# A change to a kernel

A Trainium2 kernel in raw Bass. Each change is traced through the code before it is run; then its result is given, and at the end why.

## The inputs

From the reference program:

~~~python
D_MODEL = 1024
BATCH = 1
SEQ = 512
DEPTH = 2
CONF_WIDTH = 512
CONF_KERNEL = 31
SC_WIDTH = 512
SC_KERNEL = 3
MLA_HEADS = 8
QK_NOPE = 64
QK_ROPE = 32
V_HEAD = 64
Q_LORA = 384
KV_LORA = 256
MLA_WIDTH = MLA_HEADS * V_HEAD
ROPE_THETA = 10000.0
Q_BLOCK = 128
N_BRANCH = 3
LN_EPS = 1e-5
RMS_EPS = 1e-6
DEEPNORM_ALPHA = (2 * DEPTH) ** 0.25
DEEPNORM_BETA = (8 * DEPTH) ** -0.25
ADA_SCALE = 0.5
IN_SIZES = (2 * CONF_WIDTH, CONF_WIDTH, 3 * SC_WIDTH, SC_WIDTH, Q_LORA, KV_LORA, QK_ROPE, MLA_WIDTH, N_BRANCH * D_MODEL)
D_IN = 2 * CONF_WIDTH + CONF_WIDTH + 3 * SC_WIDTH + SC_WIDTH + Q_LORA + KV_LORA + QK_ROPE + MLA_WIDTH + N_BRANCH * D_MODEL
CTX_LEN = 256
GRID_W = 64
N_MIXERS = 2
EXPAND = 2
D_INNER = EXPAND * D_MODEL
MLSTM_HEADS = 4
MLSTM_HEAD_DIM = D_INNER // MLSTM_HEADS
CHUNK = 64
CONV_K = 3
FOURIER_GROUPS = 8
FOURIER_GROUP_DIM = D_INNER // FOURIER_GROUPS
N_MLSTM_LAYERS = (DEPTH + 1) // 2
N_FOURIER_LAYERS = DEPTH // 2
EPS = 1e-6
H = MLSTM_HEADS
def setup_inputs(seed=0):
    out = dict(first_inputs(seed))
    for name, value in second_inputs(seed + 1).items():
        if name != "x":
            out[name + "_2"] = value
    return out
def setup_inputs(seed=0):
    import zlib
    import numpy as np
    out = dict(_drawn_inputs(seed))
    spreads = {}
    factors = {'b_ada': 8.0,
     'conv_a_w': 2.808,
     'conv_a_b': 8.0,
     'ln_a_g': 8.0,
     'ln_a_b': 8.0,
     'q_norm_g': 8.0,
     'kv_norm_g': 8.0,
     'w_uq': 8.0,
     'w_ukv': 4.372,
     'w_c_out': 4.558,
     'm_conv_b_2': 3.446,
     'm_b_i_2': 8.0}
    for name, (base, spread) in spreads.items():
        noise = np.random.default_rng([zlib.crc32(name.encode()), seed]).standard_normal(out[name].shape)
        drawn = base * np.exp(spread * noise) if base else spread * noise
        out[name] = __import__('jax').numpy.asarray(drawn.astype(out[name].dtype))
    for name, factor in factors.items():
        out[name] = (out[name] * factor).astype(out[name].dtype)
    return out
~~~

## The kernel

This version passes the check below. Parts that the changes do not touch are left out, as marked.

~~~python
from contextlib import ExitStack
import numpy as np
import concourse.bass as bass
from concourse import mybir
F32 = mybir.dt.float32
F32R = mybir.dt.float32r
I32 = mybir.dt.int32
ACT = mybir.ActivationFunctionType
ALU = mybir.AluOpType
AX = mybir.AxisListType.X
D = 1024
KT = D // 128
S = 512
L1 = 2
# ... lines 15 to 19 left out
ALPHA = (2 * L1) ** 0.25
# ... lines 21 to 44 left out
BASE_A = L1 * PER_LAYER
# ... lines 46 to 52 left out
for _l in range(L1):
# ... lines 54 to 80 left out
def program(nc, io, known):
    ctx = ExitStack()
    with ctx:
# ... lines 84 to 91 left out
        R_H, R_U, R_W = 0, 16 * KB, 48 * KB
# ... lines 93 to 96 left out
        uH, uL = at(R_U, [128, KT, S], F32R), at(R_U + 16 * KB, [128, KT, S], F32R)
# ... lines 98 to 123 left out
        tmp = [at(R_T + T * i, [128, S]) for i in range(5)]
# ... lines 125 to 156 left out
        banks = [ctx.enter_context(nc.psum_tensor(f"bank{i}", [128, 512], F32)) for i in range(8)]
        x_park = nc.dram_tensor("x_park", [KT, 128, S], F32, kind="Internal").ap()
        pe_done, act_done, dve_done = sem("pe_done"), sem("act_done"), sem("dve_done")
# ... lines 160 to 272 left out
        P, A, Dn = cp.when, ca.when, cd.when
# ... lines 274 to 302 left out
        ADA_ORDER = [list(dict.fromkeys(stream_tile(l, g, which, tile) for which, g, tile, _, _ in ADA_PRODUCTS[l])) for l in range(L1)]
        ADA_TILE = [[ADA_ORDER[l].index(stream_tile(l, g, which, tile)) for which, g, tile, _, _ in ADA_PRODUCTS[l]] for l in range(L1)]
        ADA_DONE = [[max(m for m, t in enumerate(tiles) if t == k) for k in range(len(order))] for tiles, order in zip(ADA_TILE, ADA_ORDER)]
        ADA_BEFORE = (0, len(ADA_ORDER[0]))
        UKV_BLOCKS = [B_UKV(l) + k for l in range(L1) for k in range(2)]
        def by_head(raw): return raw[:].rearrange("p (h t c) -> p h t c", h=HEADS, t=2)
        @block.sync
        def _(sp):
# ... lines 311 to 358 left out
            for l in range(L1):
# ... lines 360 to 377 left out
        def _(pool):
# ... lines 379 to 409 left out
            for l in range(L1):
# ... lines 411 to 440 left out
        def _(act):
# ... lines 442 to 516 left out
            for l in range(L1):
# ... lines 518 to 620 left out
                def units(step, middle):
                    if step == 0:
                        middle()
# ... lines 624 to 630 left out
                    middle()
# ... lines 632 to 727 left out
                for q in range(4):
                    for n in range(6 if q else 0):
                        merge_gate(2 * q + n // 3, n % 3)
                        if l == L1 - 1 and q == 1:
# ... lines 732 to 742 left out
                for j in range(KT):
# ... lines 744 to 749 left out
                    if l < L1 - 1:
# ... lines 751 to 762 left out
                if l < L1 - 1:
# ... lines 764 to 769 left out
                if l == L1 - 1:
# ... lines 771 to 774 left out
            for j in range(KT):
                act.wait_ge(dve_done, Dn(L1 - 1, "x_norm", j))
                if j >= 3:
                    act.wait_ge(pe_done, P("n0", "sq", j - 3))
                act.activation(sq_t[j % 3][:], x[:, j, :], ACT.Square, bias=V("ln_b", L1 - 1, j)).then_inc(act_done, a("n0", "sq", j))
            norm_std(S, KT, ("n0",), bank=5)
            split_to(AB["gates", 0] + 1 + RING)
            for j in range(KT // 2):
                layer_out(L1 - 1, j)
            for j in range(KT):
                norm_high(uH, j, S, ada[:, 2, j:j + 1], ("n0",))
                if j + KT // 2 < KT:
                    layer_out(L1 - 1, j + KT // 2)
            def xm_out(h, c, middle=None):
# ... lines 789 to 801 left out
                if middle:
                    middle()
# ... lines 804 to 1110 left out
        def _(dve):
# ... lines 1112 to 1172 left out
            def scaled_vectors():
                for l in range(L1):
# ... lines 1175 to 1204 left out
            def first_low(j):
# ... lines 1206 to 1211 left out
                low(uL[:, j, :], tmp[U_TMP[j % 3]][:], uH[:, j, :], 0, "uL", j)
# ... lines 1213 to 1229 left out
            def norm_recip(cols, label, tmp=tmp):
                wa(*label, "std")
                if cols == S:
                    dve.reciprocal(tmp[2][:, 0:S // 4], tmp[2][:, 0:S // 4]).then_inc(dve_done, d(*label, "rstd"))
                    wp(*label, "spread")
# ... lines 1235 to 1237 left out
            def norm_parts(tiles, hi, lo, js, cols, shift, label, tmp=tmp, ready=None, rstd=None):
                def low_part(j):
                    wa(*label, "uH", j)
                    dve.scalar_tensor_tensor(lo[:, j, :], tmp[3 + j % 2][:, 0:cols], shift(j), hi[:, j, :].bitcast(F32),
                                             ALU.add, ALU.subtract).then_inc(dve_done, d(*label, "uL", j))
                for j in js:
                    if j >= 2:
                        wd(*label, "uL", j - 2)
# ... lines 1246 to 1292 left out
            for l in range(L1):
# ... lines 1294 to 1303 left out
                for j in range(KT + 1 if l else 0):
                    if j < KT:
                        if j >= 3:
                            wd(l, "uL", j - 3)
                        dve.scalar_tensor_tensor(tmp[U_TMP[j % 3]][:], x[:, j, :], scale1[:, 0, j:j + 1], banks[6][:], ALU.mult, ALU.mult)\
                            .then_inc(dve_done, d(l, "u", j))
                    if j:
                        wa(l, "uH", j - 1)
                        dve.scalar_tensor_tensor(uL[:, j - 1, :], tmp[U_TMP[(j - 1) % 3]][:], scale1[:, 1, j - 1:j], uH[:, j - 1, :].bitcast(F32),
                                                 ALU.add, ALU.subtract).then_inc(dve_done, d(l, "uL", j - 1))
# ... lines 1314 to 1319 left out
                wp(l, "q", "spread")
# ... lines 1321 to 1398 left out
                def units(step, middle):
                    if step == 0:
                        middle()
# ... lines 1402 to 1408 left out
                    middle()
# ... lines 1410 to 1474 left out
                wp(l, "a", "spread")
# ... lines 1476 to 1516 left out
                if l + 1 < L1:
# ... lines 1518 to 1521 left out
                for j in range(KT):
# ... lines 1523 to 1531 left out
                    if l == L1 - 1 and j == 4:
                        norm_scales(3, 0)
                        norm_recip(CTX, ("nc",), ctx_tmp)
                    if l == L1 - 1 and j == 1:
                        clear_gates()
                    if l == L1 - 1 and j in (5, 6):
# ... lines 1538 to 1542 left out
                if l == L1 - 1:
# ... lines 1544 to 1546 left out
                if l == L1 - 1:
                    frames()
                wp(l, "x", "spread")
            for j in range(KT):
                x_norm(L1 - 1, j)
# ... lines 1552 to 1554 left out
            norm_parts(x, uH, uL, range(KT), S, lambda j: ada[:, 2, j:j + 1], ("n0",), ready=lambda j: (L1 - 1, "y", j), rstd=banks[5])
# ... lines 1556 to 1809 left out
            norm_parts(x, uH, uL, range(KT), S, lambda j: ada[:, 4, j:j + 1], ("n1",), rstd=banks[3])
# ... lines 1811 to 1877 left out
        def _(pe):
# ... lines 1879 to 1885 left out
            def chunk(out, tiles, label, ends=(), middle=None):
                for n, (b, s, xh, xl) in enumerate(tiles):
                    if n == len(tiles) // 2 and middle:
                        middle()
# ... lines 1890 to 1892 left out
                    mm = product(out, wh, wl, xh, xl, n == 0, n == len(tiles) - 1)
                    if b in ends and n + 1 < len(tiles) and tiles[n + 1][0] != b:
                        mm.then_inc(pe_done, p("block", b))
                mm.then_inc(pe_done, p(*label))
                if tiles[-1][0] in ends:
                    cp.also("block", tiles[-1][0])
                for b in ends:
                    if b in [PER_LAYER * l + ADA_FOLD for l in range(L1)]:
                        fold_quarters(b // PER_LAYER)
            def u_chunk(bank, b, label, middle=None):
                chunk(bank[:], [(b, k, uH[:, k, :], uL[:, k, :]) for k in range(KT)], label, (b,), middle)
            def key_rope_chunk(l, middle):
                b = B_KR(l)
                pe.wait_ge(weights_lo, b + 1)
                for k in range(KT):
                    if k == KT // 2 and middle:
                        middle()
                    both = hi_of(b)[:, k * 128:(k + 1) * 128]
                    pe.matmul(banks[7][:], both, uH[:, k, :], start=(k == 0), stop=False)
                    mm = pe.matmul(banks[7][:], both, uL[:, k, :], start=False, stop=(k == KT - 1))
                mm.then_inc(pe_done, p(l, "k_rope"))
                cp.also("block", b)
            def first_chunks(out, b, labels, ready, xh=uH, xl=uL):
                for k in range(KT):
                    pe.wait_ge(dve_done, ready(k))
                    for n, bank in enumerate(out):
                        if k == 0:
                            pe.wait_ge(weights_lo, b + n + 1)
                        wh, wl = w_at(b + n, k)
                        mm = product(bank[:], wh, wl, xh[:, k, :], xl[:, k, :], k == 0, k == KT - 1)
                        if k == KT - 1:
                            mm.then_inc(pe_done, p(*labels[n]))
                            cp.also("block", b + n)
            def first_four(banks, labels):
                def step(k, n):
                    pe.wait_ge(dve_done, Dn(0, "uL", k))
                    if k == 0:
                        pe.wait_ge(weights_lo, n + 1)
                    mm = product(banks[n][:], *w_at(n, k), uH[:, k, :], uL[:, k, :], k == 0, k == KT - 1)
                    if k == KT - 1:
                        mm.then_inc(pe_done, p(*labels[n]))
                        cp.also("block", n)
                def steps(*pairs):
                    for k, n in pairs:
                        step(k, n)
                stay_busy(14)
                first_rows_of(0)
                stay_busy(2)
                first_columns(0)
                stay_busy(8)
                steps((0, 0), (0, 1), (1, 0), (1, 1))
                first_rows_of(1)
                steps((0, 2))
                first_columns(1)
                steps((1, 2), (2, 0), (2, 1), (2, 2), (3, 0), (3, 1), (3, 2))
                first_rows_of(2)
                steps((0, 3))
                first_columns(2)
                steps((1, 3), (2, 3), (3, 3), *((4, n) for n in range(4)), (5, 0))
                first_rows_of(3)
                steps((5, 1))
                first_columns(3)
                steps((5, 2), (5, 3), *((k, n) for k in (6, 7) for n in range(4)))
            def fold_quarters(l):
                pe.wait_ge(dve_done, Dn("ada_quarters", l))
                n = 16 * (11, 13)[l]
                pe.matmul(banks[7][:, 0:n], fold[:], ada_quarters[:, 0:n], start=True, stop=True).then_inc(ada_taken, 1)
            def sum_rows(bank, tile, n, j, label):
                pe.matmul(bank[:], ones[:], tile, start=(j == 0), stop=(j == n - 1)).then_inc(pe_done, p(*label))
            def sum_quarters(bank, tile, first, last, label):
                for j in range(4):
                    mm = pe.matmul(bank[32 * j:32 * j + 32, 0:128], ones[:, 0:32], tile[:, 128 * j:128 * (j + 1)], start=first, stop=last)
                mm.then_inc(pe_done, p(*label))
            def spread(bank, quarters, label):
                pe.wait_ge(dve_done, Dn(*label, "rstd"))
                for j in range(4):
                    row = ident[:, 32 * j:32 * j + 1].to_broadcast([128, 32])
                    for m in range(4):
                        mm = pe.matmul(bank[32 * m:32 * (m + 1), 128 * j:128 * (j + 1)], row, quarters[:, 0:128], start=True, stop=True)
                mm.then_inc(pe_done, p(*label, "spread"))
# ... lines 1973 to 1985 stand in the diff
                    pe.wait_ge(act_done, A(*label, "sq", j))
                    if tmp is sq_t:
                        sum_quarters(banks[bank], sq_t[j % 3], j == 0, j == KT - 1, (*label, "sq", j))
                        continue
                    tile = tmp[j % 2]
                    pe.matmul(banks[bank][:, 0:cols], ones[:], tile[:, 0:cols], start=(j == 0), stop=(j == KT - 1))\
                        .then_inc(pe_done, p(*label, "sq", j))
            def sums_of_two(label, total, square):
                pe.wait_ge(dve_done, Dn(*label, "added", KT - 2))
                sum_quarters(banks[3], total, True, False, (*label, "sq_first"))
                pe.wait_ge(act_done, A(*label, "sq", KT - 1))
                sum_quarters(banks[3], square, False, True, (*label, "sq", KT - 1))
            def first_rows_of(g):
                if g:
                    pe.wait_ge(dve_done, Dn("first_out", g - 1))
                for k in range(KT):
                    if k % 4 == 0:
                        pe.wait_ge(shift_landed[g][k // 4], 16)
                        pe.wait_ge(scale_landed[g][k // 4], 16)
                    for j in range(4):
                        tile = ada_first[g][(SHIFT, SCALE)[j // 2]][k // 4][:, k % 4, 128 * (j % 2):128 * (j % 2 + 1)]
                        mm = pe.matmul(banks[7][32 * j:32 * j + 32, 0:128], c_act[:, k, 0:1].to_broadcast([128, 32]), tile,
                                       start=(k == 0), stop=(k == KT - 1))
                mm.then_inc(pe_done, p("first_rows", g))
            def first_columns(g):
                if g == 0:
                    pe.wait_ge(ident_landed, 16)
                pe.wait_ge(dve_done, Dn("first_rows", g))
                pe.transpose(banks[7][:, 128:256], first_rows[g][:], ident[:]).then_inc(pe_done, p("first_columns", g))
            def stay_busy(n):
                for _ in range(n):
                    pe.matmul(banks[5][:, 0:128], ones[:], ones[:], start=True, stop=True)
            pe.wait_ge(dve_done, Dn("c_act"))
            for l in range(L1):
                if l:
                    keep_busy(5, 1)
                    spread(banks[6], tmp[2], (l - 1, "x"))
                    keep_busy(5, 2)
                turn = lambda: spread(banks[2], tmp[2], (l, "q"))
                if l:
                    first_chunks(banks[0:2], B_QL(l), [(l, "q_lat", j) for j in range(2)], lambda k: Dn(l, "uL", k))
                    u_chunk(banks[4], B_QL(l) + 2, (l, "q_lat", 2))
                    u_chunk(banks[3], B_KVL(l), (l, "kv_lat", 0))
                else:
                    first_four([banks[0], banks[1], banks[4], banks[3]], [*((l, "q_lat", j) for j in range(3)), (l, "kv_lat", 0)])
                    u_chunk(banks[6], B_KVL(l) + 1, (l, "kv_lat", 1))
                for j in range(3):
                    pe.wait_ge(act_done, A(l, "q_lat_sq", j))
                    sum_quarters(banks[2], tmp[U_TMP[j]], j == 0, j == 2, (l, "q_sq", j))
                if l:
                    u_chunk(banks[6], B_KVL(l) + 1, (l, "kv_lat", 1), turn)
                key_rope_chunk(l, None if l else turn)
                pe.wait_ge(act_done, A(l, "q_std"))
                for j in range(2):
                    pe.wait_ge(act_done, A(l, "kv_lat_sq", j))
                    if j == 0:
                        pe.wait_ge(dve_done, Dn(l, "qn", 2))
                    sum_rows(banks[2], tmp[j % 2][:], 2, j, (l, "kv_sq", j))
                for k in range(3):
                    pe.wait_ge(dve_done, Dn(l, "qnL", k))
                    if k == 0:
                        pe.wait_ge(weights_lo, B_UQ(l) + 1)
                    mm = product(banks[Q_BANK[0]][:], *w_at(B_UQ(l), k), qnH[:, k, :], qnL[:, k, :], k == 0, k == 2)
                mm.then_inc(pe_done, p(l, "q", 0))
                for h in range(1, HEADS):
                    if h >= 4:
                        pe.wait_ge(act_done, A(l, "q", h - 4))
                        pe.wait_ge(dve_done, Dn(l, "q_pe", h - 4))
                    tiles = [(B_UQ(l) + (3 * h + k) // 8, (3 * h + k) % 8, qnH[:, k, :], qnL[:, k, :]) for k in range(3)]
                    ends = [B_UQ(l) + i for i in range(3) if 3 * h <= 8 * i + 7 < 3 * h + 3]
                    chunk(banks[Q_BANK[h % 4]][:], tiles, (l, "q", h), ends)
                pe.wait_ge(dve_done, Dn(l, "knL", 1))
                b = B_UKV(l)
                for n in range(HEADS // 2):
                    if n == 0:
                        pe.wait_ge(dve_done, Dn(l, "k_rope"))
                    if n >= 2:
                        pe.wait_ge(act_done, A(l, "k", 2 * n - 3))
                    chunk(banks[KV_BANK[n % 2]][:], [(b + k, n, knH[:, k, :], knL[:, k, :]) for k in range(2)], (l, "k", n))
                for t in range(4):
# ... lines 2066 to 2106 left out
                def units(step, middle):
                    if step == 0:
                        middle()
# ... lines 2110 to 2113 left out
                    middle()
# ... lines 2115 to 2125 left out
                    units(2 * j, mid)
                    def mid(j=j):
                        pe.wait_ge(dve_done, Dn(l, "a", j - 1) if j else Dn(l, "q_pe", 7))
                        u_chunk(banks[1], B_A(l) + 2 * j + 1, (l, "a1", j))
                    units(2 * j + 1, mid)
                for j in range(NA):
                    for k, name in enumerate(("xb", "gc", "gb", "bg")):
                        def mid(j=j, k=k, name=name):
                            if name == "xb":
                                if j:
                                    pe.wait_ge(dve_done, Dn(l, "bc", j - 1))
                                else:
                                    pe.wait_ge(act_done, A(l, "a2", NA - 1))
                            if name == "gc":
                                pe.wait_ge(dve_done, Dn(l, "bsilu", j - 1) if j else Dn(l, "a", NA - 1))
                            if name == "gb":
                                pe.wait_ge(act_done, A(l, "xb", j))
                            if name == "bg":
                                pe.wait_ge(dve_done, Dn(l, "bp", j))
                            u_chunk(banks[k % 2], B_B(l) + 4 * j + k, (l, name, j))
                        units(8 + 4 * j + k, mid)
                for j in range(NA):
                    def mid(j=j):
                        if j >= 2:
                            pe.wait_ge(dve_done, Dn(l, "ag", j - 2))
                        else:
                            pe.wait_ge(dve_done, Dn(l, ("bc", "bsilu")[j], NA - 1))
                        u_chunk(banks[j % 2], B_AG(l) + j, (l, "ag", j))
                    units(24 + j, mid)
                for j in range(NA):
                    def mid(j=j):
                        pe.wait_ge(dve_done, Dn(l, "csilu", j - 2) if j >= 2 else Dn(l, "ag", 2 + j))
                        u_chunk(banks[j % 2], B_CG(l) + j, (l, "cg", j))
                    units(28 + j, mid)
                def merge(jj, k, middle=None):
                    n = 3 * jj + k
                    b = B_Y(l) + 9 * (jj // 2) + 3 * (jj % 2) + k
                    pe.wait_ge(*((act_done, A(l, "mg", *divmod(n - 2, 3))) if n >= 2 else (dve_done, Dn(l, "csilu", 2 + n))))
                    u_chunk(banks[n % 2], b, (l, "mg", jj, k), middle)
                for j in range(NA):
                    if j == 2:
                        turn_unit(31)
                    pe.wait_ge(dve_done, Dn(l, "tap", j, TAPS_A - 1))
                    sum_rows(banks[7], a_acc[:, j, :], NA, j, (l, "a_mean_", j))
                cp.also(l, "a_mean")
                pv_pair(15)
                merge(0, 0)
                for j in range(NA):
                    pe.wait_ge(act_done, A(l, "a_sq", j))
                    if j == 0:
                        pe.wait_ge(act_done, A(l, "exp", 30))
                    sum_quarters(banks[3], a_sq_t[j], j == 0, j == NA - 1, (l, "a_sq", j))
                merge(0, 1, lambda: spread(banks[3], tmp[2], (l, "a")))
                for q in range(4):
                    for c in range(2):
                        for k in range(3):
                            if q or c or k > 1:
                                merge(2 * q + c, k)
                    for c in range(2):
                        jj = 2 * q + c
                        for k in range(3):
                            n = 3 * jj + k
                            if n == 0:
                                pe.wait_ge(dve_done, Dn(l, "aL", NA - 1))
                                pe.wait_ge(dve_done, Dn(l, "a_cent", NA - 1))
                                pe.wait_ge(act_done, A(l, "a_std"))
                                pe.wait_ge(act_done, A(l, "probs_t", 31))
                                pe.wait_ge(act_done, A(l, "o", 15))
                            if n >= 5:
                                pe.wait_ge(dve_done, Dn(l, "gy", *divmod(n - 5, 3)))
                            b, half = B_Y(l) + 9 * q + 6 + (3 * c + k) // 2, (3 * c + k) % 2
                            xh, xl = ((aH, aL), (bH, bL), (cH, cL))[k]
                            chunk(banks[2 + n % 5][:], [(b, 4 * half + i, xh[:, i, :], xl[:, i, :]) for i in range(NA)],
                                  (l, "yb", jj, k), (b,) if half else ())
                pe.wait_ge(act_done, A(l, "mg", KT - 1, 2))
                first_chunks(banks[0:2], B_O(l), [(l, "wo", j) for j in range(2)], lambda k: Dn(l, "mL", k), mH, mL)
                for j in range(2, KT):
                    pe.wait_ge(dve_done, Dn(l, "r", j - 2))
                    chunk(banks[j % 2][:], [(B_O(l) + j, k, mH[:, k, :], mL[:, k, :]) for k in range(KT)], (l, "wo", j), (B_O(l) + j,))
                    if l == L1 - 1 and 2 <= j <= 4:
# ... lines 2206 to 2213 stand in the diff
            def pair(b, slots, lat, con, bank_pair, label, free, end, middle=None):
                latents, context = bank_pair
                for f in free:
                    pe.wait_ge(*f)
                pe.wait_ge(weights_lo, b + 1)
                for n, s in enumerate(slots):
                    if n == len(slots) // 2 and middle:
                        middle()
                    wh, wl = w_at(b, s)
                    first, last = n == 0, n == len(slots) - 1
                    product(banks[latents][:], wh, wl, *lat(n), first, last)
                    mm = product(banks[context][:, 0:CTX], wh, wl, *con(n), first, last)
                mm.then_inc(pe_done, p(*label))
                if end:
                    cp.also("block", b)
            def gate(kt, lat, con, label, free):
                for f in free:
                    pe.wait_ge(*f)
                h, last = label[1], label == ("gate_k", MH - 1, NC - 1)
                w = gate_w[h % 2][:, kt, :]
                for n in range(2):
                    pe.matmul(banks[7][0:GATE_ROWS, :], w, lat[n], start=False, stop=(last and n == 1))
                    mm = pe.matmul(banks[6][0:GATE_ROWS, 0:CTX], w, con[n], start=False, stop=(last and n == 1))
                mm.then_inc(pe_done, p(*label))
            def start_gates():
                pe.wait_ge(dve_done, Dn("gate_zero"))
                pe.wait_ge(dve_done, Dn(L1 - 1, "x_norm", KT - 1))
                pe.matmul(banks[7][:], gate_zero[:], vec[0:32, 0:512], start=True, stop=False)
                pe.matmul(banks[6][:, 0:CTX], gate_zero[:], vec[0:32, 0:CTX], start=True, stop=False)
            def xm(h, c, middle=None):
                if h == 0:
                    free = [(act_done, A("xm", 0, 0))] if c == 3 else []
                elif h == 1 and c < 3:
                    free = [(act_done, A("xm", *((0, 2), (0, 1), (1, 0))[c]))]
                elif c == 0:
                    free = [(act_done, A("xm", h - 1, 3))]
                elif c == 1 and h > 1:
                    free = [(dve_done, Dn("qcL", h - 1, 2))]
                elif c == 3 and h == 1:
                    free = [(dve_done, Dn("qcL", 0, 2))]
                else:
                    free = [(act_done, A("xm", h, c - 1))]
                pair(AB["x", h, c], range(KT), lambda k: (uH[:, k, :], uL[:, k, :]), lambda k: (cH2[:, k, :], cL2[:, k, :]),
                     X_BANK(h, c), ("xm", h, c), free, True, middle)
            def gate_x(h, c):
                pe.wait_ge(act_done, A("xm", h, c))
                if c == 0:
                    pe.wait_ge(dve_done, Dn("gate_w", h))
                for bank, first, n in ((banks[7], CTX, S // 2), (banks[6], 0, CTX // 2)):
                    for half in range(2):
                        part = xm_f[c % 2][:, first + n * half:first + n * (half + 1)]
                        for k in range(2):
                            row = 64 * half + 32 * k
                            mm = pe.matmul(bank[row:row + 8, n * half:n * (half + 1)], gate_v[h % 2][:, c, 8 * k:8 * k + 8], part, start=False, stop=False)
                mm.then_inc(pe_done, p("gate_x", h, c))
            def gates_of_two(h, c):
                gate_x(h, c)
                gate_x(h, c + 1)
            def gate_q(h, e):
                gate(GQ + e, (qH[:, e, :], qL[:, e, :]), (qcH[:], qcL[:]), ("gate_q", h, e), [(dve_done, Dn("qcL", h, e))])
            def gate_k(h, e):
                gate(GK + e, (kH[:, e, CTX:], kL[:, e, CTX:]), (kH[:, e, 0:CTX], kL[:, e, 0:CTX]), ("gate_k", h, e),
                     [(dve_done, Dn("kL", h, e, 1))])
            def projected(name, h, e, free):
                xcl = lambda k: (xcH[:, k, CTX:], xcL[:, k, CTX:])
# ... lines 2279 to 2286 stand in the diff
            keep_busy(7, 1)
            start_gates()
            for k in range(KT):
                pe.wait_ge(dve_done, Dn("n0", "uL", k))
                for c in range(2):
                    mm = product(banks[c][:], *w_at(AB["x", 0, c], k), uH[:, k, :], uL[:, k, :], k == 0, k == KT - 1)
                    if k == KT - 1:
                        mm.then_inc(pe_done, p("xm", 0, c))
                        cp.also("block", AB["x", 0, c])
            for c in (2, 3):
                xm(0, c, None if c == 3 else lambda: gates_of_two(0, 0))
            for h in range(MH):
                more = h + 1 < MH
                if more:
                    xm(h + 1, 0, lambda: gates_of_two(h, 2))
                    if h == 0:
                        xm(1, 1)
                        xm(1, 2, lambda: gates_of_two(1, 0))
                else:
                    gates_of_two(h, 2)
                b = AB["q", h, 0]
                for k in range(NC):
                    pe.wait_ge(*((xc_low, NC * h + k if h else k + 1) if h or k < 3 else (dve_done, Dn("last_low"))))
                    for e in range(3 if h else 2):
                        if k == 0:
                            pe.wait_ge(weights_lo, b + e // 2 + 1)
                            if e == 0:
                                pe.wait_ge(act_done, A("s", h - 1, 3) if h else A("xm", 0, 3))
                            elif e == 1:
                                pe.wait_ge(act_done, A("s", h - 1, 2) if h else A("xm", 1, 1))
                            else:
                                pe.wait_ge(act_done, A("xm", h + 1, 0) if more else A("xm", h, 3))
                        latents, context = QUERY_BANK[e]
                        w = w_at(b + e // 2, 4 * (e % 2) + k)
                        product(banks[latents][:], *w, xcH[:, k, CTX:], xcL[:, k, CTX:], k == 0, k == NC - 1)
                        mm = product(banks[context][:, 0:CTX], *w, xcH[:, k, 0:CTX], xcL[:, k, 0:CTX], k == 0, k == NC - 1)
                        if k == NC - 1:
                            mm.then_inc(pe_done, p("q", h, e))
                            if e == 1:
                                cp.also("block", b)
                if h == 0:
                    projected("q", 0, 2, [(act_done, A("xm", 1, 2))])
                gate_q(h, 0)
                gate_q(h, 1)
                projected("q", h, 3, [(dve_done, Dn("qcL", h, 0))])
                gate_q(h, 2)
                if more and h:
                    xm(h + 1, 1)
                for e in range(NC):
                    projected("k", h, e, [(dve_done, (Dn("qcL", h, 1), Dn("qcL", h, 3), Dn("kL", h, 0, 1), Dn("kL", h, 1, 1))[e])])
                    if e == 0:
                        gate_q(h, NC - 1)
                    else:
                        gate_k(h, e - 1)
                if more:
                    xm(h + 1, 2 if h else 3, (lambda: gates_of_two(h + 1, 0)) if h else None)
                gate_k(h, NC - 1)
                for i in range(4):
                    latents, context = S_BANK[i % 2]
                    if i >= 2:
                        pe.wait_ge(act_done, A("s", h, i - 2))
                    for k in range(NC):
                        qh, ql = qH[:, k, 128 * i:128 * (i + 1)], qL[:, k, 128 * i:128 * (i + 1)]
                        product(banks[latents][:], qh, ql, kH[:, k, CTX:], kL[:, k, CTX:], k == 0, k == NC - 1)
                        mm = product(banks[context][:, 0:CTX], qh, ql, kH[:, k, 0:CTX], kL[:, k, 0:CTX], k == 0, k == NC - 1)
                    mm.then_inc(pe_done, p("scores", h, i))
                    if more and h and i == 0:
                        xm(h + 1, 3)
            def o_chunk(h, i):
                if h or i:
                    pe.wait_ge(*((act_done, A("o", h, i - 1)) if i else (dve_done, Dn("x2", h - 1, 4))))
                else:
                    pe.wait_ge(act_done, A("s", MH - 1, 3))
                u_chunk(banks[0], B_Z(h) + 2 * i, ("o", h, i))
            def z_chunk(h, i):
                if h or i:
                    pe.wait_ge(dve_done, Dn("z_gate", h, i - 1) if i else Dn("x2", h - 1, 5))
                u_chunk(banks[1], B_Z(h) + 2 * i + 1, ("z", h, i))
            o_chunk(0, 0)
            pe.wait_ge(dve_done, Dn("g_G"))
# ... lines 2367 to 2461 left out
            spread(banks[3], tmp[2], ("n1",))
# ... lines 2463 to 2498 left out
            first_chunks(banks[0:2], B_FU(0), [("fu", 0, c) for c in range(2)], lambda k: Dn("n1", "uL", k))
# ... lines 2500 to 2530 left out
            spread(banks[3], f_rstd, ("nf",))
# ... lines 2532 to 2574 left out
def vectors_of(g):
# ... lines 2576 to 2581 left out
    for l in range(L1):
# ... lines 2583 to 2658 left out
def layout(inputs):
    g = {k: np.asarray(v) for k, v in inputs.items()}
    vectors = vectors_of(g)
    blocks = [b for l in range(L1) for b in layer_blocks(g, l)]
# ... lines 2663 to 2691 left out
~~~

## The check

Each version is built for the chip and then run in the instruction-level simulator with its race detector on. The run must end, and the outputs must be finite and agree with the reference within bounds. A version can fail by a data race, a semaphore race, a deadlock, NaN or inf, wrong values, a read of memory that it has not written, or a refusal by the build. The simulator fills memory that was never written with NaN and refuses most reads of bytes that still belong to an earlier tile.

## Change 1, to the kernel above

~~~diff
--- before.py
+++ after.py
@@ -1973,13 +1973,11 @@
             def keep_busy(bank, n):
                 for _ in range(n):
                     pe.matmul(banks[bank][:], ones[:], vec[:, 0:512], start=True, stop=True)
-            def context_tile(c, middle=None):
+            def context_tile(c, ks):
                 b = AB["x", 0, c]
-                pe.wait_ge(dve_done, Dn("nc", "uL", KT - 1))
                 pe.wait_ge(weights_lo, b + 1)
-                for k in range(KT):
-                    if k == KT // 2 and middle:
-                        middle()
+                for k in ks:
+                    pe.wait_ge(dve_done, Dn("nc", "uL", k))
                     product(banks[2 + c][:, 0:CTX], *w_at(b, k), cH2[:, k, :], cL2[:, k, :], k == 0, k == KT - 1)
             def norm_sums(js, cols, label, tmp=tmp, bank=3):
                 for j in js:
@@ -2206,8 +2204,10 @@
                         norm_sums(range(3 * j - 6, min(3 * j - 3, KT)), CTX, ("nc",), ctx_tmp, 4)
                 pe.wait_ge(dve_done, Dn(l, "r_sum", KT - 2))
                 sum_rows(banks[6], tmp[3][:], 2, 0, (l, "x_mean_first"))
+                context_tile(0, range(2))
                 pe.wait_ge(dve_done, Dn(l, "r", KT - 1))
                 sum_rows(banks[6], x[:, KT - 1, :], 2, 1, (l, "x_mean"))
+                context_tile(0, range(2, 5))
                 for j in range(KT):
                     pe.wait_ge(act_done, A(l, "x_sq", j))
                     sum_quarters(banks[3], sq_t[j % 3], j == 0, j == KT - 1, (l, "x_sq", j))
@@ -2279,8 +2279,10 @@
                 xcc = lambda k: (xcH[:, k, 0:CTX], xcL[:, k, 0:CTX])
                 pair(AB[name, h, e // 2], [4 * (e % 2) + k for k in range(NC)], xcl, xcc, QUERY_BANK[e] if name == "q" else KEY_BANK[e % 2],
                      (name, h, e), free, e % 2 == 1)
-            context_tile(0, lambda: spread(banks[6], tmp[2], (L1 - 1, "x")))
-            context_tile(1)
+            context_tile(0, range(5, 6))
+            spread(banks[6], tmp[2], (L1 - 1, "x"))
+            context_tile(0, range(6, KT))
+            context_tile(1, range(KT))
             norm_sums(range(KT), S, ("n0",), sq_t, 5)
             keep_busy(7, 1)
             spread(banks[5], tmp[2], ("n0",))
~~~

### Trace

1. The diff, hunk by hunk.
 - Hunk 1: `context_tile(c, middle=None)` becomes `context_tile(c, ks)`. The single wait on `Dn("nc", "uL", KT - 1)` becomes one wait per k. The wait `weights_lo >= b + 1` stays. Writes `banks[2 + c][:, 0:CTX]`; reads `cH2`, `cL2` and block `AB["x", 0, c]`.
 - Hunk 2: `context_tile(0, range(2))` goes in after the `x_mean_first` sum and `context_tile(0, range(2, 5))` after the `x_mean` sum. Touches bank 2, with bank 6 (means) and bank 3 (`x_sq`) as neighbours.
 - Hunk 3: the two old calls become `context_tile(0, range(5, 6))`, `spread(banks[6], ...)`, `context_tile(0, range(6, KT))`, `context_tile(1, range(KT))`.

2. Does the split cover the contraction exactly once? KT = 1024 // 128 = 8. The pieces for c = 0 are k = 0,1; then 2,3,4; then 5; then 6,7. That is 0..7, each once, with `k == 0` starting at the first piece and `k == KT - 1` stopping in the last. For c = 1, k = 0..7 runs in one call into bank 3. On a single pass the sums are complete.

3. Is the per-k wait strong enough for the operands? Product k reads `cH2[:, k, :]` and `cL2[:, k, :]`. In `norm_parts` the low part does `wa(*label, "uH", j)` before writing `lo[:, j, :]` and incrementing `d(*label, "uL", j)`. So the count for (`nc`, `uL`, k) implies that both the high tile k and the low tile k are written. The call that binds `hi` and `lo` to `cH2` and `cL2` for `nc` is left out; the label is the one the old wait used. The narrower wait covers the narrower read.

4. Which bank-2 users come before the new position? In the same layer `chunk(banks[2 + n % 5][:], ...)` writes bank 2 at n = 0, 5, 10, 15, 20. The last, n = 20, is drained by `gy` of `divmod(20, 3)` = (6, 2). That wait does not stand directly at the new call, since n = 25 does not exist. The waits for n = 21..23 cover `gy` 16..18. The later `first_chunks(banks[0:2], B_O(l), ..., lambda k: Dn(l, "mL", k), mH, mL)` waits on `mL` up to k = 7, the merged result of all `gy` including (6, 2); the lines that form `mL` are left out, but the dependence is of data on the in-order vector engine. By `Dn(l, "r", ...)` the position is later still. No conflict is shown here.

5. Which iterations reach the new calls? The lines added in hunk 2 stand at sixteen spaces, level with `pe.wait_ge(dve_done, Dn(l, "r_sum", KT - 2))` and `sum_rows(banks[6], tmp[3][:], 2, 0, (l, "x_mean_first"))`. Those are the body of `for l in range(L1):` at twelve spaces, and their labels carry l. The `if l == L1 - 1 and 2 <= j <= 4:` above guards only `norm_sums`, inside the j loop. With L1 = 2 the calls are therefore issued at l = 0 and again at l = 1. No printed line restricts them to the last layer.

6. Can the waits be met at l = 0? The call `context_tile(0, range(2))` first does `pe.wait_ge(weights_lo, b + 1)` with b = `AB["x", 0, 0]`, a block of the second part, and then `pe.wait_ge(dve_done, Dn("nc", "uL", 0))`. The question is where the vector engine makes that second count.
 In the vector program `norm_recip(CTX, ("nc",), ctx_tmp)` stands under `if l == L1 - 1 and j == 4:`, so it runs in layer 1. The low parts need that reciprocal, and the following guarded lines, `if l == L1 - 1 and j in (5, 6):`, are partly left out. On the tensor side the sums they rest on, `norm_sums(range(3 * j - 6, min(3 * j - 3, KT)), CTX, ("nc",), ctx_tmp, 4)`, are under `l == L1 - 1` with j = 2, 3, 4. So the `nc` statistics do not exist before the tensor engine is in its layer-1 `wo` loop.

7. Does anything let the vector engine get to layer 1 while the tensor engine stands at l = 0? The vector layer body ends in `wp(l, "x", "spread")`. For l = 0 that count comes from `spread(banks[6], tmp[2], (l - 1, "x"))`, which the tensor engine issues at the head of its l = 1 pass, behind the new wait. Before that, the layer-0 mean is unfinished too: `sum_rows(..., (l, "x_mean"))` and the `x_sq` sums stand after `context_tile(0, range(2))`.
 The cycle is: tensor at l = 0 waits for (`nc`, `uL`, 0); vector must pass `wp(0, "x", "spread")` to make it; tensor issues that spread only after its wait. Each engine runs its own stream and the streams meet only through semaphores, as the Trainium skill's architecture overview says, so nothing steps past a blocked wait.

8. Could the count be met early by other increments on `dve_done`? `dve_done` is a running count and `Dn` names a value in the vector program's order. The value for (`nc`, `uL`, 0) lies after every layer-0 vector increment, because `norm_recip` for `nc` is in layer 1. The layer-0 vector program alone cannot reach it. The weights wait points the same way: layer-1 blocks are released by tensor work not yet issued, though the ring's handling is left out, so it is not needed for the finding.

9. Hunk 3, briefly. The spread still precedes `context_tile(1, ...)`, and `spread` waits on `rstd`, which lies after the standard deviation taken from bank 3's `x_sq` sums. That keeps bank 3 drained before its context write. No new fault there, and the operands are the same kinds as before, legal for a matmul.

10. Weighing. The arithmetic split, the operand waits and the bank order hold in the last layer. The fault is placement: the calls run unconditionally at l = 0, where the tensor engine waits for a layer-1 vector result that itself needs the tensor engine's later layer-0 and layer-1 work. It is met on every schedule, before any value can go wrong. The forecast is a deadlock.

Verdict before the run: it deadlocks (chance of passing: 3 in 100).

### Result

The version deadlocked.

~~~text
DeadlockException: Deadlock detected!
simulate(): machine quiescent with 32 timeline(s) still parked — deadlock:
  core 0 I-1032: parked on SemWait { wait: SyncWait { sync_type: semaphore, id: 103, ant_name: Some("weights_hi"), wait_mode: sem_ge_imm, wait_value: Some(91), wait_reg: None }, receive_overhead_ns: 35 }
  core 0 I-12736: parked on SemWait { wait: SyncWait { sync_type: semaphore, id: 104, ant_name: Some("weights_lo"), wait_mode: sem_ge_imm, wait_value: Some(176), wait_reg: None }, receive_overhead_ns: 12 }
  core 0 I-21799: parked on SemWait { wait: SyncWait { sync_type: semaphore, id: 104, ant_name: Some("weights_lo"), wait_mode: sem_ge_reg, wait_value: None, wait_reg: Some("SP_tmp_587") }, receive_overhead_ns: 0 }
[cut]
~~~

## Trying a fix

Steps 5 to 7 found it: both `context_tile` calls also run at l = 0. Step 6 names the first wait, `weights_lo >= b + 1`; the parked `weights_lo` wait for 176 is likely that one. The message is cut. Both calls need the guard `l == L1 - 1`.

~~~diff
--- before.py
+++ after.py
@@ -2205,8 +2205,10 @@
                 pe.wait_ge(dve_done, Dn(l, "r_sum", KT - 2))
                 sum_rows(banks[6], tmp[3][:], 2, 0, (l, "x_mean_first"))
-                context_tile(0, range(2))
+                if l == L1 - 1:
+                    context_tile(0, range(2))
                 pe.wait_ge(dve_done, Dn(l, "r", KT - 1))
                 sum_rows(banks[6], x[:, KT - 1, :], 2, 1, (l, "x_mean"))
-                context_tile(0, range(2, 5))
+                if l == L1 - 1:
+                    context_tile(0, range(2, 5))
                 for j in range(KT):
                     pe.wait_ge(act_done, A(l, "x_sq", j))
~~~

With both guards, layer 0 issues its means, squares and spread as before the change, and bank 2 receives k = 0 to 7 once. The remaining risk is in layer 1: the calls now stand ahead of the `x_sq` sums. If a left-out line makes the `nc` low tiles up to 4, or the split of block `AB["x", 0, 0]`, wait for those sums, a second deadlock shows. The old order does not exclude that, but a pass is likelier. Chance of passing: 84 in 100.

The patched version passed the check.

The pass confirms that the two guards cure the deadlock; the patched version was not run on a chip. They add no order and give up no part of the change: the last layer still issues k = 0 to 4 early. The forecast's worry about the `x_sq` sums was a guess at left-out lines, and it did not come true. Neither guard was tested alone. The printed lines show no other place to mend.

## Why change 1 failed

The rule comes from the code: an engine's stream is in order, so a wait placed ahead of what its own condition needs never ends. Before the change both `context_tile` calls stood after the loop over layers, so no trip at l = 0 met them. A chip would hang too: the Trainium skill's page on hangs names unsatisfiable semaphore waits as a cause. That is not run.

The trace in hindsight. The trace's forecast of a deadlock was right. Step 5 decided it, and steps 6 and 7 showed that the condition lies beyond layer 0. Step 7 likely names the wrong wait in "tensor at l = 0 waits for (`nc`, `uL`, 0)": the `weights_lo` wait stands before that one, and the tensor engine likely stops there; the `nc` wait behind it would close the cycle as step 7 describes. Step 8's remark on the weights rests on left-out lines: it holds if the blocks pass through the ring in order, since the block waited for, `AB["x", 0, 0]`, belongs to the second part and would then come after layer 1's blocks. The counts hold: eight k values, bank 2 at n = 0, 5, 10, 15, 20, `gy` (6, 2). Steps 3 and 4 leaned on left-out lines for the `nc` operands and `mL`; the patched version keeps those waits and passed. No second fault showed.

To carry over. When work of a later stage is moved up into a loop over layers, check on which trips it runs, and whether every wait it brings can be met on each of those trips without work that stands behind it on the same engine, be it needed directly or by way of another engine.
